# A change to a kernel

A Trainium2 kernel in Tile for eight cores. Each change is traced through the code before it is run; then its result is given, and at the end why.

## The inputs

From the reference program:

~~~python
D_MODEL = 1024
BATCH = 1
SEQ = 1024
DEPTH = 2
GRID_W = 64
CTX_LEN = 256
HEAD_DIM = 64
EPS = 1e-6
NEG_INF = -1e30
A_HEADS = 8
A_KV_HEADS = 2
A_GROUP = A_HEADS // A_KV_HEADS
A_WINDOW = 128
A_BLOCK = 128
A_WIDTH = A_HEADS * HEAD_DIM
A_KV_WIDTH = A_KV_HEADS * HEAD_DIM
ROPE_BASE = 10000.0
B_GROUPS = 4
B_WIDTH = B_GROUPS * HEAD_DIM
CONV_W = 3
R_HEADS = 4
R_WIDTH = R_HEADS * HEAD_DIM
R_CHUNK = 128
F_GROUPS = 4
F_WIDTH = F_GROUPS * HEAD_DIM
N_BRANCH = 4
IN_NAMES = ("a_q", "a_k", "a_v", "a_z", "b_u", "b_b", "b_c", "b_z", "r_q", "r_k", "r_v", "r_z", "f_u", "f_z", "merge")
IN_SIZES = (A_WIDTH, A_KV_WIDTH, A_KV_WIDTH, A_WIDTH, B_WIDTH, B_WIDTH, B_WIDTH, B_WIDTH,
            R_WIDTH, R_WIDTH, R_WIDTH, R_WIDTH, F_WIDTH, F_WIDTH, N_BRANCH * D_MODEL)
IN_WIDTH = sum(IN_SIZES)
CTX_KV_NAMES = ("a_k", "a_v", "r_k", "r_v")
kernel_name = "hybrid_gated_branch_diffusion_trunk"
_drawn_inputs = setup_float32
def setup_float32(seed: int = 0) -> dict:
    key = jax.random.key(0)
    ks = jax.random.split(key, 18)
    f32 = jnp.float32
    def nrm(k, shape, scale):
        return jax.random.normal(k, shape, f32) * scale
    decay_base = jnp.log(2.0 ** (5.0 + jnp.arange(R_HEADS, dtype=f32)) - 1.0)
    return {
        "x": nrm(ks[0], (BATCH, SEQ, D_MODEL), 1.0),
        "c": nrm(ks[1], (BATCH, D_MODEL), 1.0),
        "ctx": nrm(ks[2], (BATCH, CTX_LEN, D_MODEL), 1.0),
        "c_ctx": nrm(ks[3], (D_MODEL,), 1.0),
        "w_ada": nrm(ks[4], (DEPTH, D_MODEL, 3 * D_MODEL), 0.5 * D_MODEL ** -0.5),
        "b_ada": nrm(ks[5], (DEPTH, 3 * D_MODEL), 0.02),
        "norm_pre": 1.0 + nrm(ks[6], (DEPTH, D_MODEL), 0.05),
        "norm_post": 1.0 + nrm(ks[7], (DEPTH, D_MODEL), 0.05),
        "w_in": nrm(ks[8], (DEPTH, D_MODEL, IN_WIDTH), D_MODEL ** -0.5),
        "attn_sink": nrm(ks[9], (DEPTH, A_HEADS), 0.5),
        "conv_w": nrm(ks[10], (DEPTH, CONV_W, B_WIDTH), CONV_W ** -0.5),
        "conv_b": nrm(ks[11], (DEPTH, B_WIDTH), 0.02),
        "ret_decay": decay_base + nrm(ks[12], (DEPTH, 2, R_HEADS), 0.1),
        "w_o_attn": nrm(ks[13], (DEPTH, A_WIDTH, D_MODEL), A_WIDTH ** -0.5),
        "w_o_conv": nrm(ks[14], (DEPTH, B_WIDTH, D_MODEL), B_WIDTH ** -0.5),
        "w_o_ret": nrm(ks[15], (DEPTH, R_WIDTH, D_MODEL), R_WIDTH ** -0.5),
        "w_o_fourier": nrm(ks[16], (DEPTH, F_WIDTH, D_MODEL), F_WIDTH ** -0.5),
        "w_out": nrm(ks[17], (DEPTH, D_MODEL, D_MODEL), D_MODEL ** -0.5),
    }
def setup_float32(seed=0):
    import zlib
    import numpy as np
    out = dict(_drawn_inputs(seed))
    spreads = {}
    factors = {'norm_post': 2.73, 'attn_sink': 8.0, 'conv_b': 8.0}
    for name, (base, spread) in spreads.items():
        noise = np.random.default_rng([zlib.crc32(name.encode()), seed]).standard_normal(out[name].shape)
        drawn = base * np.exp(spread * noise) if base else spread * noise
        out[name] = __import__('jax').numpy.asarray(drawn.astype(out[name].dtype))
    for name, factor in factors.items():
        out[name] = (out[name] * factor).astype(out[name].dtype)
    return out
def setup_inputs():
    return {k: jnp.asarray(v).astype(jnp.bfloat16) for k, v in setup_float32(0).items()}
~~~

## The kernel

This version passes the check below. Parts that the changes do not touch are left out, as marked.

~~~python
import numpy as np
import ml_dtypes
import concourse.bass as bass
import concourse.tile as tile
from concourse import mybir
F32 = mybir.dt.float32
BF16 = mybir.dt.bfloat16
I32 = mybir.dt.int32
AF = mybir.ActivationFunctionType
ALU = mybir.AluOpType
AX = mybir.AxisListType
GROUPS = [list(range(8))]
RING = 8
EPS = 1e-6
BIG_NEG = -1e30
R8 = ("core_a", "core_b", "hbm")
OFF = dict(a_q=0, a_kv=512, a_z=768, b_u=1280, b_b=1536, b_c=1792, b_z=2048,
           r_q=2304, r_k=2560, r_v=2816, r_z=3072, f_u=3328, f_z=3584, merge=3840)
def input_shard_spec():
    return {
        "x": (None, R8, None),
        "ctx": (None, R8, None),
        "w_ada": (None, None, R8),
        "b_ada": (None, R8),
        "w_o_attn": (None, None, R8),
        "w_o_conv": (None, None, R8),
        "w_o_ret": (None, None, R8),
        "w_o_fourier": (None, None, R8),
    }
T1 = {}
_o = 0
for _n, _w in (("cos", 128), ("sin", 128), ("eD", 256), ("mD", 256), ("eDc", 128), ("mDc", 128), ("exi", 256),
               ("mask", 256), ("dft", 2048), ("dftc", 128)):
    T1[_n] = (_o, _w)
    _o += _w
T1W = _o
T1S = 1280
T2 = {}
_o = 0
for _n, _w in (("eU", 16), ("mU", 16), ("ekw", 2), ("ekc", 4), ("halo", 4)):
    T2[_n] = (_o, _w)
    _o += _w
T2W = _o
def _tables():
    t1 = np.zeros((8, 128, T1W), np.float64)
    t2 = np.zeros((8, 128, T2W), np.float64)
    p = np.arange(128)
    inv = 10000.0 ** (-np.arange(0, 32, 2) / 32.0)
    for c in range(8):
        def put1(name, v):
            o, w = T1[name]
            t1[c][:, o:o + w] = np.asarray(v).reshape(-1, w) if np.ndim(v) > 1 else v
        q = p[:, None]
        j = p[None, :]
        m = np.zeros((128, 256))
        m[:, 0:128] = np.where((j >= q) & (c > 0), 0.0, BIG_NEG)
        m[:, 128:256] = np.where((j <= q) & (c < 7), 0.0, BIG_NEG)
        put1("mask", m)
        n = 128 * c + p
        row, col = n // 64, n % 64
        d = p % 64
        a, half, i = d // 32, (d % 32) // 16, d % 16
        pos = np.where(a[:, None] == 0, row[None, :], col[None, :])
        ang = pos * inv[i][:, None]
        put1("cos", np.cos(ang))
        put1("sin", np.sin(ang) * np.where(half == 0, -1.0, 1.0)[:, None])
        dft = np.zeros((128, 8, 256))
        for s in range(8):
            nn = 128 * s + p
            ph = 2 * np.pi * ((nn[:, None] * n[None, :]) % 1024) / 1024
            dft[:, s, 0:128] = np.cos(ph)
            dft[:, s, 128:256] = -np.sin(ph)
        put1("dft", dft.reshape(128, 2048))
        nc_ = 32 * c + np.arange(32)
        dc = np.zeros((128, 2, 64))
        for k in range(2):
            nn = 128 * k + p
            ph = 2 * np.pi * ((nn[:, None] * nc_[None, :]) % 256) / 256
            dc[:, k, 0:32] = 2 * np.cos(ph)
            dc[:, k, 32:64] = -2 * np.sin(ph)
        put1("dftc", dc.reshape(128, 128))
        def put(name, v):
            o, w = T2[name]
            t2[c][:, o:o + w] = np.asarray(v).reshape(-1, w) if np.ndim(v) > 1 else v
        s = np.arange(8)
        eU = np.stack([np.maximum(128 * (c - 1 - s), 0), np.maximum(128 * (s - c - 1), 0)])
        mU = np.stack([(s < c) * 1.0, (s > c) * 1.0])
        put("eU", eU.reshape(-1))
        put("mU", mU.reshape(-1))
        put("ekw", np.stack([127 - p, p], 1))
        jj = np.stack([p, 128 + p], 1)
        put("ekc", np.concatenate([255 - jj + 128 * c, jj + 128 * (7 - c)], 1))
        mm, cc = p[:, None], p[None, :]
        put1("eD", np.concatenate([np.maximum(cc - mm, 0), np.maximum(mm - cc, 0)], 1))
        put1("mD", np.concatenate([(cc >= mm) * 1.0, (mm >= cc) * 1.0], 1))
        ii = nc_[None, None, :]
        j3 = jj[:, :, None]
        put1("eDc", np.stack([np.maximum(ii - j3, 0), np.maximum(j3 - ii, 0)], 1).reshape(128, -1))
        put1("mDc", np.stack([(ii >= j3) * 1.0, (j3 >= ii) * 1.0], 1).reshape(128, -1))
        put1("exi", np.concatenate([p + 1, 128 - p]))
        put("halo", np.array([c > 0, c < 7, c > 0, c < 7]) * 1.0)
    k = np.arange(64)
    ph = 2 * np.pi * ((k[:, None] * k[None, :]) % 64) / 64
    z = np.zeros((64, 64))
    cd = np.block([[np.cos(ph), z], [z, np.cos(ph)]]) / 256
    sd = np.block([[np.sin(ph), z], [z, np.sin(ph)]]) / 256
    bones = np.block([[np.ones((64, 64)), z], [z, np.ones((64, 64))]]) / 64
    ind = np.zeros((128, 128))
    for t in range(4):
        ind[t, 32 * t:32 * t + 32] = 1
    cb = np.concatenate([np.eye(128), cd, sd, bones, np.ones((128, 128)) / 1024, ind, np.roll(np.eye(128), 64, 0)], 1)
    cf = np.concatenate([np.eye(128), bones], 1)
    bf = ml_dtypes.bfloat16
    return t1.astype(bf), t2.astype(np.float32), cb.astype(bf), cf.astype(np.float32)
def kernel(tc, ins, outs):
    nc = tc.nc
    t1_np, t2_np, cb_np, cf_np = _tables()
    t1_d = nc.inline_tensor(t1_np, name="tab_core_bf")
    t2_d = nc.inline_tensor(t2_np, name="tab_core_f32")
    cb_d = nc.inline_tensor(cb_np, name="tab_const_bf")
    cf_d = nc.inline_tensor(cf_np, name="tab_const_f32")
    pid = nc.partition_id()
    prev = (pid + 7) % 8
    nxt = (pid + 1) % 8
    colw = (pid + pid // 2 + (pid + 3) // 8 + ((pid + 2) // 8) * 2 + (pid + 1) // 8) * 256
    import contextlib
    with contextlib.ExitStack() as es:
        cpool = es.enter_context(tc.sbuf_pool(name="const", bufs=1))
        apool = es.enter_context(tc.sbuf_pool(name="act", bufs=1))
        wpool = es.enter_context(tc.sbuf_pool(name="wts", bufs=1))
        tpool = es.enter_context(tc.sbuf_pool(name="tmp", bufs=2))
        psum = es.enter_context(tc.psum_pool(name="ps", bufs=1))
        def pj():
            return psum.tile([128, 512], F32, name="pj", bufs=2)
        def ax(dt=F32):
            return psum.tile([128, 512 if dt == F32 else 1024], dt, name="ax" if dt == F32 else "axb", tag="ax", bufs=2)
        def sc():
            return psum.tile([128, 1024], F32, name="sc", bufs=2)
        warm = cpool.tile([128, 4], F32, name="warm")
        nc.vector.memset(warm[:], 1.0)
        nc.scalar.activation(warm[:, 1:2], warm[:, 0:1], AF.Tanh)
        cT = cpool.tile([128, 2, 8], BF16, name="cT")
        nc.sync.dma_start(out=cT[:, 0, :], in_=ins["c"][0, :].rearrange("(p j) -> p j", j=8))
        nc.sync.dma_start(out=cT[:, 1, :], in_=ins["c_ctx"][:].rearrange("(p j) -> p j", j=8))
        def ring(name):
            return wpool.tile([128, 2048], BF16, name=name, tag="ring", bufs=RING)
        def load_ada(l):
            src = ins["w_ada"][l].rearrange("(p j) c -> p j c", j=8)
            r = []
            for hf in range(2):
                t = ring("wada")[:, 0:1536].rearrange("p (j c) -> p j c", j=4)
                nc.sync.dma_start(out=t, in_=src[:, 4 * hf:4 * hf + 4, :])
                r.append(t)
            return r
        rdec = cpool.tile([128, 16], BF16, name="rdec")
        nc.sync.dma_start(out=rdec[:], in_=ins["ret_decay"][:, :, :].rearrange("l d h -> (l d h)").partition_broadcast(128))
        wada = [load_ada(0), None]
        xrow = apool.tile([128, 1024], BF16, name="xrow", tag="kwc")
        crow = apool.tile([32, 1024], BF16, name="crow", tag="th")
        cb = cpool.tile([128, 896], BF16, name="cb")
        nc.scalar.dma_start(out=cb[:], in_=cb_d[:, :])
        nc.scalar.dma_start(out=xrow[:], in_=ins["x"][0])
        nc.scalar.dma_start(out=crow[:], in_=ins["ctx"][0])
        def load_bada(l):
            t = tpool.tile([1, 384], BF16, name="bada", tag=("rot", "bada1")[l], bufs=1)
            nc.sync.dma_start(out=t[:], in_=ins["b_ada"][l, :].unsqueeze(0))
            return t
        bada = [load_bada(0), None]
        def pace(dma, trigger):
            tc.add_manual_dep(dma.ins, trigger.ins.name, mybir.DependencyInfo(mybir.DependencyClass.Sync, mybir.DependencyReason.DATA),
                              reason="weights behind the exchange")
        vrow = cpool.tile([48, 128], BF16, name="vrow")
# ... lines 173 to 176 left out
        t1 = cpool.tile([128, T1W], BF16, name="t1")
        t2 = cpool.tile([128, T2W], F32, name="t2")
        cf = cpool.tile([128, 128], F32, name="cf")
        sinkr = cpool.tile([1, 16], BF16, name="sinkr")
        sinkc = cpool.tile([4, 2], BF16, name="sinkc")
        def load_tables1():
            nc.sync.dma_start(out=t2[:], in_=t2_d[bass.ds(pid, 1)].squeeze(0))
            nc.sync.dma_start(out=t1[:, 0:T1S], in_=t1_d[bass.ds(pid, 1)].squeeze(0)[:, 0:T1S])
        def load_tables2(trigger):
                r = nc.sync.dma_start(out=cf[:], in_=cf_d[:, 128:256])
                pace(r, trigger)
                nc.sync.dma_start(out=sinkr[:], in_=ins["attn_sink"][:, :].rearrange("l h -> (l h)").unsqueeze(0))
                for b in range(2):
                    nc.sync.dma_start(out=sinkc[2 * b:2 * b + 2, :], in_=ins["attn_sink"][0, :].rearrange("(g u b) -> b u g", u=2, b=2)[b])
        def load_tables3():
            return nc.sync.dma_start(out=t1[:, T1S:T1W], in_=t1_d[bass.ds(pid, 1)].squeeze(0)[:, T1S:T1W])
        ident = cb[:, 0:128]
        cd_t, sd_t = cb[:, 128:256], cb[:, 256:384]
# ... lines 195 to 199 left out
        onesrow = cpool.tile([1, 128], BF16, name="onesrow")
        nc.vector.memset(onesrow[:], 1.0)
        def t1s(name):
            o, w = T1[name]
            return t1[:, o:o + w]
        def t2s(name):
            o, w = T2[name]
            return t2[:, o:o + w]
        def wchunk(l, off):
            t = ring("wc")[:].rearrange("p (k c) -> p k c", k=8)
            d = nc.sync.dma_start(out=t, in_=ins["w_in"][l].rearrange("(k p) c -> p k c", p=128)[:, :, bass.ds(off, 256)])
            return t, d
        W = [dict() for _ in range(2)]
        P1 = ("a_kv", "r_k", "r_v", "f_u", "b_u", "b_c", "r_q")
        def load_p1(l, names):
            first = None
            for n in names:
                W[l][n], d = wchunk(l, colw if n == "col" else OFF[n])
                first = first or d
            return first
        def load_wm(l, j):
            t = ring("wm")[:].rearrange("p (k i c) -> p k i c", k=8, i=2)
            src = ins["w_in"][l].rearrange("(k p) c -> p k c", p=128)
            first = None
            for i in range(2):
                d = nc.sync.dma_start(out=t[:, :, i, :], in_=src[:, :, bass.ds(pid * 128 + (OFF["merge"] + 1024 * (2 * j + i)), 128)])
                first = first or d
            W[l].setdefault("m", []).append(t)
            return first
        def load_out(l, trigger=None):
            w = W[l]
            first = None
            wo = wpool.tile([128, 10, 128], BF16, name="wo", bufs=1)
            for n, o, m in (("w_o_attn", 0, 4), ("w_o_conv", 4, 2), ("w_o_ret", 6, 2), ("w_o_fourier", 8, 2)):
                d = nc.sync.dma_start(out=wo[:, o:o + m, :], in_=ins[n][l].rearrange("(t p) c -> p t c", p=128))
                first = first or d
            after = contextlib.ExitStack()
# ... lines 237 to 241 left out
            for j in range(4):
                t = ring("wout")[:].rearrange("p (k c) -> p k c", k=2)
                nc.sync.dma_start(out=t, in_=ins["w_out"][l].rearrange("(k p) c -> p k c", p=128)[:, 2 * j:2 * j + 2, :])
                w["out"].append(t)
            after.close()
        load_p1(0, P1[0:2])
        load_tables1()
        cf32 = cpool.tile([128, 16], F32, name="cf32")
        cth = cpool.tile([128, 16], F32, name="cth")
        csil = cpool.tile([128, 2, 8], BF16, name="csil")
# ... lines 252 to 255 left out
        lgB = cpool.tile([128, 16], F32, name="lgB")
        tA = cpool.tile([128, 16], F32, name="tA")
        tB = cpool.tile([128, 16], F32, name="tB")
        nc.vector.tensor_scalar(out=tA[:], in0=rdec[:], scalar1=-1.0, scalar2=None, op0=ALU.mult)
        nc.vector.tensor_tensor(out=tA[:], in0=tA[:], in1=rdec[:], op=ALU.min)
        with tc.issue_after(cth_i.ins):
            ex_i = nc.scalar.activation(tB[:], tA[:], AF.Exp)
        with tc.issue_after(ex_i.ins):
            ln_i = nc.scalar.activation(tB[:], tB[:], AF.Ln, bias=1.0)
        with tc.issue_after(ln_i.ins):
            nc.scalar.activation(warm[:, 2:3], warm[:, 0:1], AF.Sqrt)
        nc.vector.tensor_scalar(out=tA[:], in0=rdec[:], scalar1=0.0, scalar2=None, op0=ALU.min)
        nc.vector.tensor_tensor(out=lgB[:], in0=tA[:], in1=tB[:], op=ALU.subtract)
        modc = cpool.tile([128, 2, 24, 2], F32, name="modc")
        modin = cpool.tile([128, 2, 6], F32, name="modin")
        modr = [cpool.tile([128, 8, 6], F32, name=f"modr{l}") for l in range(2)]
        def buffers_a(l):
            n = 160 if l == 0 else 128
            b = dict(hTall=apool.tile([128, 8, 8 * n], BF16, name="hTall", tag="big"),
                     r2=apool.tile([128, 8, 2 * n], BF16, name="r2"),
                     g1ca=apool.tile([128, 8, 264], BF16, name="g1ca"),
                     g1xa=apool.tile([128, 8, 768], BF16, name="g1xa"))
            if l == 0:
                b["mod0"] = modr[0]
            return b
        def buffers_b(l):
            n = 160 if l == 0 else 128
            b = dict(ysB=apool.tile([128, 8, 6 * n], BF16, name="ysB"),
                     ysA=apool.tile([128, 8, 4 * n], BF16, name="ysA", tag="g1xa"),
                     tot0=apool.tile([128, 8, 64], BF16, name="tot0"),
                     tot64=apool.tile([128, 8, 64], BF16, name="tot64"))
            if l == 0:
                b["mod1"] = modr[1]
                b["tot128"] = apool.tile([128, 8, 32], BF16, name="tot128")
            return b
        class Exchange:
            def __init__(self, outs_):
                self.b = outs_
                self.es = contextlib.ExitStack()
                self.cc = self.es.enter_context(tc.collective(replica_groups=GROUPS, shared_outs=[t[:] for t in outs_.values()], sems=len(outs_)))
                self.n = 0
            def send(self, name, src, **kw):
                t = self.b[name]
                sem = self.cc.sems[self.n]
                self.n += 1
                inc = self.cc.remote_dma_broadcast_einops(t[:], src, remote_sem=sem, **(kw or dict(repeat="R p f -> S p R f" if len(src.shape) == 2 else "R p k f -> S p R (k f)")))
                self.cc.wait_inc(sem, inc, acquire=[t[:]])
                return t
            def close(self):
                self.es.close()
        X = Exchange(buffers_a(0))
        def ada(l):
            ps = pj()
            for t in range(3):
                for j in range(8):
                    nc.tensor.matmul(ps[:, 2 * t:2 * t + 2], lhsT=wada[l][j // 4][:, j % 4, t * 128:(t + 1) * 128], rhs=csil[:, :, j],
                                     start=(j == 0), stop=False)
                nc.tensor.matmul(ps[:, 2 * t:2 * t + 2], lhsT=bada[l][:, t * 128:(t + 1) * 128], rhs=onesrow[:, 0:2],
                                 start=False, stop=True)
            nc.vector.tensor_copy(out=modin[:, l], in_=ps[:, 0:6])
            X.send(f"mod{l}", modin[:, l])
        xT = apool.tile([128, 8, 160], F32, name="xT", bufs=1)
        for hf in range(2):
# ... lines 319 to 322 left out
        cps = psum.tile([128, 1024], BF16, name="pjb", tag="pj", bufs=2)
# ... lines 324 to 326 left out
        sq = apool.tile([128, 8, 160], BF16, name="sq", tag="ctall")
# ... lines 328 to 331 left out
        vcol = cpool.tile([128, 48], F32, name="vcol")
        nc.vector.tensor_copy(out=vcol[:], in_=vps[:, 0:48])
        ada(0)
        d_i = load_p1(0, P1[2:3])
        pace(d_i, X.cc.last_trigger)
        with tc.issue_after(d_i.ins):
            load_p1(0, P1[3:4])
            load_p1(0, P1[4:] + ("col",))
        smod = cpool.tile([128, 2, 8, 2], F32, name="smod")
        gmod = cpool.tile([128, 2, 8, 2], F32, name="gmod")
        def mods(l):
            nc.vector.tensor_copy(out=modc[:, l].rearrange("p g c -> p (g c)"), in_=modr[l][:].rearrange("p r f -> p (r f)"))
            nc.vector.scalar_tensor_tensor(out=smod[:, l], in0=modc[:, l, 8:16, :], scalar=1.0,
                                           in1=vcol[:, l * 8:l * 8 + 8].unsqueeze(2).to_broadcast([128, 8, 2]),
                                           op0=ALU.add, op1=ALU.mult)
            nc.vector.tensor_tensor(out=gmod[:, l], in0=modc[:, l, 16:24, :],
                                    in1=vcol[:, 16 + l * 8:16 + l * 8 + 8].unsqueeze(2).to_broadcast([128, 8, 2]), op=ALU.mult)
        mods(0)
        lgP = cpool.tile([128, 2, 2, 2], F32, name="lgP")
        lgBv = lgB[:].rearrange("p (l d h) -> p l d h", l=2, d=2)
        sm = cpool.tile([128, 2, 56], F32, name="sm")
# ... lines 353 to 355 left out
        XI = cpool.tile([128, 2, 2, 2, 128], BF16, name="XI")
        DT = cpool.tile([128, 2, 4, 128], BF16, name="DT")
        DTc = cpool.tile([128, 4, 64], BF16, name="DTc")
        def decay_logs():
            lv = lgB[:].rearrange("p (l d a b) -> p l d a b", l=2, d=2, a=2)
            for l in range(2):
                for b in range(2):
                    nc.vector.tensor_copy(out=lgP[b * 64:(b + 1) * 64, l], in_=lv[b * 64:(b + 1) * 64, l, :, :, b])
# ... lines 364 to 377 left out
        def decay_big(l):
            eng = nc.vector if l == 0 else nc.gpsimd
            exi = t1s("exi").rearrange("p (d n) -> p d n", d=2)
            eD = t1s("eD").rearrange("p (d n) -> p d n", d=2)
# ... lines 382 to 385 left out
            ed = apool.tile([128, 2, 4, 128], F32, name="ed", tag=("th", "Uw")[l])
            for d in range(2):
                for h in range(4):
                    nc.scalar.activation(ed[:, d, h], eD[:, d], AF.Exp, scale=lgBv[:, l, d, h:h + 1])
                eng.tensor_tensor(out=ed[:, d], in0=ed[:, d], in1=mD[:, d, :].unsqueeze(1).to_broadcast([128, 4, 128]), op=ALU.mult)
            eng.tensor_tensor(out=DT[:, l], in0=ed[:, 0], in1=ed[:, 1], op=ALU.add)
            if l == 0:
                edc = apool.tile([128, 2, 4, 64], F32, name="edc", tag="Uw")
                eDc = t1s("eDc").rearrange("p (d n) -> p d n", d=2)
                mDc = t1s("mDc").rearrange("p (d n) -> p d n", d=2)
                for d in range(2):
                    for h in range(4):
                        nc.scalar.activation(edc[:, d, h], eDc[:, d], AF.Exp, scale=lgBv[:, 0, d, h:h + 1])
                    eng.tensor_tensor(out=edc[:, d], in0=edc[:, d], in1=mDc[:, d, :].unsqueeze(1).to_broadcast([128, 4, 64]), op=ALU.mult)
                eng.tensor_tensor(out=DTc[:], in0=edc[:, 0], in1=edc[:, 1], op=ALU.add)
        def rstd_from(ps_ap, shape, eps, name):
            v = tpool.tile(shape, F32, name=name + "v", tag="rsv", bufs=1)
            y = tpool.tile(shape, F32, name=name + "y", tag="rsy", bufs=1)
            t = tpool.tile(shape, F32, name=name + "t", tag="rst", bufs=1)
# ... lines 405 to 414 left out
        def rstd_sqrt(ms_ap, n, eps, name):
            y = tpool.tile([128, 160], F32, name=name, tag="rsq", bufs=2)
            nc.scalar.activation(y[:, 0:n], ms_ap, AF.Sqrt, bias=epsc[eps])
            nc.vector.reciprocal(out=y[:, 0:n], in_=y[:, 0:n])
            return y
        epsc = {}
        for ec, ev in enumerate((EPS, 16 * EPS)):
            e_t = cpool.tile([128, 1], F32, name=f"eps{ec}")
            nc.vector.memset(e_t[:], ev)
            epsc[ev] = e_t[:]
        def ms_matmul(sq, n):
            ms = ax()
            for t in range(8):
                nc.tensor.matmul(ms[:, 0:n], lhsT=ones_b, rhs=sq[:, t, 0:n], start=(t == 0), stop=(t == 7))
            return ms[:, 0:n]
        def new_sq():
            return apool.tile([128, 8, 160], BF16, name="sq", tag="ctall", bufs=1)
        SHUF = [(i + 16) % 32 for i in range(32)]
        def rope(dsts, src, T):
            rot = tpool.tile([128, 6, 128], BF16, name="rot", bufs=1)
            m1 = tpool.tile([128, 6, 128], BF16, name="rm1", bufs=1)
            nc.vector.stream_shuffle(out=rot[:, 0:T], in_=src, mask=SHUF)
            nc.vector.tensor_tensor(out=m1[:, 0:T], in0=src, in1=t1s("cos").unsqueeze(1).to_broadcast([128, T, 128]), op=ALU.mult)
            nc.vector.tensor_tensor(out=rot[:, 0:T], in0=rot[:, 0:T], in1=t1s("sin").unsqueeze(1).to_broadcast([128, T, 128]), op=ALU.mult)
            for dst, a, b in dsts:
                nc.vector.tensor_tensor(out=dst, in0=m1[:, a:b], in1=rot[:, a:b], op=ALU.add)
        for l in range(2):
            upd = l == 0
            NR = 160 if upd else 128
            w = W[l]
            rs = rstd_sqrt(ms_matmul(sq, 160), 160, EPS, "pre")
            hT = apool.tile([128, 8, 160], BF16, name="hT", bufs=1)
            xn = apool.tile([128, 8, 160], F32, name="xn", tag="Uw", bufs=1)
            for eng, a, b in ((nc.gpsimd, 6, 8), (nc.vector, 0, 3), (nc.vector, 3, 6)):
                eng.tensor_tensor(out=xn[:, a:b], in0=xT[:, a:b], in1=rs[:].unsqueeze(1).to_broadcast([128, b - a, 160]), op=ALU.mult)
            tmpc = tpool.tile([128, 8, 32], F32, name="tmpc", bufs=1)
            nc.vector.tensor_tensor(out=tmpc[:], in0=xn[:, :, 128:160], in1=smod[:, l, :, 1:2].to_broadcast([128, 8, 32]), op=ALU.mult)
            nc.vector.tensor_tensor(out=hT[:, :, 128:160], in0=tmpc[:], in1=modc[:, l, 0:8, 1:2].to_broadcast([128, 8, 32]), op=ALU.add)
            for t in range(8):
                if t % 3 != 2:
                    h_i = nc.scalar.activation(hT[:, t, 0:128], xn[:, t, 0:128], AF.Identity, scale=smod[:, l, t, 0:1], bias=modc[:, l, t, 0:1])
                else:
                    nc.vector.tensor_scalar(out=hT[:, t, 0:128], in0=xn[:, t, 0:128], scalar1=smod[:, l, t, 0:1],
                                            scalar2=modc[:, l, t, 0:1], op0=ALU.mult, op1=ALU.add)
            with tc.issue_after(h_i.ins):
                nc.scalar.activation(warm[:, 1:2], warm[:, 0:1], AF.Exp)
            hTall = X.send("hTall", hT[:, :, 0:NR])
            if l == 0:
                load_tables2(X.cc.last_trigger)
            else:
                wm_late = X.cc.last_trigger
            def proj(wt, n=NR):
                ps = pj()
                for c in range(2):
                    for k in range(8):
                        nc.tensor.matmul(ps[:, c * n:(c + 1) * n], lhsT=wt[:, k, c * 128:(c + 1) * 128], rhs=hT[:, k, 0:n], start=(k == 0), stop=(k == 7))
                return ps[:, 0:2 * n].rearrange("p (c n) -> p c n", c=2)
            NT = 8 if upd else 6
            man = contextlib.ExitStack()
            man.enter_context(tc.manual_schedule(engines={mybir.EngineType.PE, mybir.EngineType.Activation, mybir.EngineType.DVE, mybir.EngineType.Pool}))
            g1c = apool.tile([128, 264], BF16, name="g1c")
            ctv = g1c[:, 0:256].rearrange("p (y n) -> p y n", y=8)
            kr_in = apool.tile([128, 5, 128], BF16, name="kr_in")
            avr = apool.tile([128, 128], BF16, name="avr")
            g1x = apool.tile([128, 768], BF16, name="g1x")
            rkT = apool.tile([128, 2, 128], BF16, name="rkT")
# ... lines 481 to 489 left out
            rvT = apool.tile([128, 2, 128], BF16, name="rvT")
# ... lines 491 to 495 left out
            fuT = apool.tile([128, 2, 128], BF16, name="fuT")
# ... lines 497 to 500 left out
            bu = apool.tile([128, 2, 160], BF16, name="bu")
# ... lines 502 to 506 left out
            cu = apool.tile([128, 2, 130], F32, name="cu")
            cuc = apool.tile([128, 2, 34], F32, name="cuc")
# ... lines 509 to 511 left out
            if upd:
                nc.vector.tensor_tensor(out=cuc[:, :, 1:33], in0=ps[:, :, 128:160], in1=bu[:, :, 128:160], op=ALU.mult)
                nc.vector.tensor_copy(out=g1c[:, 260:264].rearrange("p (e t) -> p t e", e=2), in_=cuc[:, :, 1:33:31])
            else:
                nc.vector.memset(g1c[:, 260:264], 0.0)
                nc.vector.memset(g1c[:, 192:256], 0.0)
            g1ca = X.send("g1ca", g1c[:])
            tp = ax(BF16)
            for i, src in enumerate((rkT[:, 0], rkT[:, 1], rvT[:, 0], rvT[:, 1], avr[:], fuT[:, 0], fuT[:, 1])):
                nc.tensor.transpose(tp[:, i * 128:(i + 1) * 128], src, ident)
            rkr = apool.tile([128, 256], BF16, name="rkr")
            rvr = apool.tile([128, 256], BF16, name="rvr")
            kw = apool.tile([128, 2, 256], BF16, name="kw")
# ... lines 525 to 532 left out
            rqc = apool.tile([128, 2, 32], BF16, name="rqc")
# ... lines 534 to 543 left out
            nc.vector.tensor_copy(out=uv[64:128], in_=upv[64:128, :, 64:128])
            g1xa = X.send("g1xa", g1x[:])
            if l == 0:
                d_i = load_tables3()
                pace(d_i, X.cc.last_trigger)
                with tc.issue_after(d_i.ins):
                    load_wm(l, 0)
            else:
                d_i = load_wm(1, 1)
                pace(d_i, X.cc.last_trigger)
            q_ro = apool.tile([128, 6, 128], BF16, name="q_ro")
            rope([(q_ro[:, 4:6], 0, 2)], kr_in[:, 3:5], 2)
            cv = apool.tile([128, 2, 160], F32, name="cv", tag="yr")
            parts = [(cu, 128, 0)] + ([(cuc, 32, 128)] if upd else [])
            def convcol(wi, t):
                return vcol[:, 32 + l * 6 + wi * 2 + t:33 + l * 6 + wi * 2 + t]
# ... lines 560 to 564 left out
            p2 = apool.tile([128, 8, 2, NR], BF16, name="p2", tag="p2")
            chunks = [(0, 64), (64, 64)] + ([(128, 32)] if upd else [])
            def col_chunk(r0, wd):
                for c in range(2):
                    ps = pj()
                    for k in range(8):
                        nc.tensor.matmul(ps[:, 0:8 * wd], lhsT=w["col"][:, k, c * 128:(c + 1) * 128], rhs=hav[:, :, k, r0:r0 + wd],
                                         start=(k == 0), stop=(k == 7))
                    nc.scalar.copy(p2[:, :, c, r0:r0 + wd], ps[:, 0:8 * wd].rearrange("p (s n) -> p s n", s=8))
            if l == 0:
                decay_big(0)
            qxi = apool.tile([128, 2, 2, 128], BF16, name="qxi")
            for d in range(2):
                nc.vector.tensor_tensor(out=qxi[:, d], in0=q_ro[:, 4:6], in1=XI[:, l, d], op=ALU.mult)
            sT = apool.tile([128, 4, 128], BF16, name="sT")
            sTv = sT[:].rearrange("p (a b) n -> p a b n", a=2)
            DTv = DT[:, l].rearrange("p (a b) n -> p a b n", a=2)
            for b in range(2):
                P = slice(b * 64, (b + 1) * 64)
# ... lines 584 to 588 left out
            ctall = apool.tile([128, 8, 256], BF16, name="ctall")
            def ctxT(y, kt):
                return ctall[:, y, kt * 128:(kt + 1) * 128]
            kall = apool.tile([128, 640], BF16, name="kall")
            ksw = apool.tile([128, 640], BF16, name="ksw")
            vall = apool.tile([128, 5, 128], BF16, name="vall")
            rkc = apool.tile([128, 2, 256], BF16, name="rkc")
            rvc = apool.tile([128, 2, 256], BF16, name="rvc")
# ... lines 597 to 606 left out
            kwc = apool.tile([128, 2, 2, 256], BF16, name="kwc")
# ... lines 608 to 636 left out
            Uw = apool.tile([128, 9, 256], BF16, name="Uw")
# ... lines 638 to 640 left out
            nc.vector.tensor_copy(out=kall[:, 256:384], in_=g1x[:, 0:128])
            for eng, a, b in ((nc.gpsimd, 5, 8), (nc.vector, 0, 5)):
                eng.tensor_tensor(out=Uw[:, a:b].rearrange("p s (a e) -> p s a e", a=4),
                                  in0=g1xa[:, a:b, 512:768].rearrange("p s (a e) -> p s a e", a=4),
                                  in1=wU[:, l, a:b].rearrange("p s a d -> p s (a d)").unsqueeze(3).to_broadcast([128, b - a, 4, 64]), op=ALU.mult)
# ... lines 646 to 648 left out
            if upd:
                col_chunk(*chunks[2])
            r2 = X.send("r2", p2[:].rearrange("p s c n -> p s (c n)"), rearrange="R p S f -> S p R f")
            r2_i = X.cc.last_trigger
            if l == 0:
                d_i = load_wm(l, 1)
                pace(d_i, r2_i)
                with tc.issue_after(d_i.ins):
                    wada[1] = load_ada(1)
                    bada[1] = load_bada(1)
                    load_out(l)
                    load_p1(1, P1 + ("col",))
            else:
                load_out(l, r2_i)
            th = apool.tile([128, 4, 1280], BF16, name="th")
            cols = [0, 512, 1024]
            def gate(r0, wd, c0, units=range(4)):
                n = 8 * wd
                for i in units:
                    ps = pj()
                    for k in range(8):
                        nc.tensor.matmul(ps[:, 0:n], lhsT=w["m"][i // 2][:, k, i % 2, :], rhs=hav[:, :, k, r0:r0 + wd], start=(k == 0), stop=(k == 7))
                    nc.scalar.activation(th[:, i, c0:c0 + n], ps[:, 0:n], AF.Tanh, scale=0.5)
# ... lines 672 to 682 left out
            Rt = apool.tile([128, 2, 2, 64], BF16, name="Rt")
# ... lines 684 to 687 left out
            rope([(q_ro[:, 0:4], 0, 4)], r2v[:, 0:4, 0:128], 4)
            qc = r2v[:, 0:4, 128:160] if upd else None
            bb = r2v[:, 8:10]
            ys = apool.tile([128, 10, 160], BF16, name="ys")
            zs = apool.tile([128, 10, 160], BF16, name="zs")
            for a, b, o in ((10, 16, 4), (4, 8, 0)):
                n = b - a
                th_ = tpool.tile([128, 6, 160], BF16, name="zth", bufs=1)
# ... lines 696 to 702 left out
            if upd:
                sTc = apool.tile([128, 4, 64], BF16, name="sTc")
                sTcv = sTc[:].rearrange("p (a b) n -> p a b n", a=2)
                DTcv = DTc[:].rearrange("p (a b) n -> p a b n", a=2)
                for b in range(2):
                    P = slice(b * 64, (b + 1) * 64)
# ... lines 709 to 716 left out
            for h in range(4):
                a, b = h // 2, h % 2
                P = slice(b * 64, (b + 1) * 64)
# ... lines 720 to 726 left out
            yr = apool.tile([128, 2, 160], F32, name="yr")
# ... lines 728 to 733 left out
            y2 = apool.tile([128, 2, 160], BF16, name="y2")
# ... lines 735 to 748 left out
            PQ = apool.tile([128, 2, 256], BF16, name="PQ")
            nc.scalar.copy(PQ[:], fp[:].rearrange("p (c n) -> p c n", c=2))
            if upd:
                fuc = apool.tile([128, 2, 256], BF16, name="fuc")
# ... lines 753 to 763 left out
                PQc = apool.tile([128, 2, 64], BF16, name="PQc")
# ... lines 765 to 771 left out
                    nc.tensor.matmul(fov[:, ct, 128:160], lhsT=cd_t, rhs=PQc[:, ct, 0:32], start=True, stop=False)
                    nc.tensor.matmul(fov[:, ct, 128:160], lhsT=sd_t, rhs=PQc[:, ct, 32:64], start=False, stop=True)
            nc.vector.tensor_tensor(out=ys[:, 8:10, 0:NR], in0=fov[:, :, 0:NR], in1=zs[:, 8:10, 0:NR], op=ALU.mult)
            pool_es.close()
            X.close()
            X = Exchange(buffers_b(l))
            ysB = X.send("ysB", ys[:, 4:10, 0:NR])
            def softmax_T(s_ps, n, kts, dst):
                nm = tpool.tile([128, 1], F32, name="nm", bufs=4)
                nc.vector.tensor_reduce(out=nm[:], in_=s_ps, op=ALU.max, axis=AX.X, negate=True)
                p = tpool.tile([128, 641], BF16, name="p", bufs=2)
                ss = tpool.tile([128, 1], F32, name="ss", bufs=4)
                nc.scalar.activation(p[:, 0:n], s_ps, AF.Exp, bias=nm[:], accum_out=ss[:])
                nc.vector.reciprocal(out=ss[:], in_=ss[:])
                pn = tpool.tile([128, 256], BF16, name="pn", bufs=1)
                nc.vector.tensor_scalar(out=pn[:, 0:n - 1], in0=p[:, 0:n - 1], scalar1=ss[:], scalar2=None, op0=ALU.mult)
                pt = ax(BF16)
                for kt in range(kts):
                    nc.tensor.transpose(pt[:, kt * 128:(kt + 1) * 128], pn[:, kt * 128:(kt + 1) * 128], ident)
                return pt
            if upd:
                qcc = apool.tile([128, 4, 32], BF16, name="qcc")
                nc.vector.tensor_copy(out=qcc[:], in_=qc)
                oc = ax()
                for g in range(2):
                    P = slice(g * 64, (g + 1) * 64)
                    s_ps = sc()
                    for b in range(2):
                        B = slice(b * 64, (b + 1) * 64)
                        kk = kall if b == g else ksw
                        nc.tensor.matmul(s_ps[B, 0:256], lhsT=qcc[B, 2 * g:2 * g + 2, :].rearrange("p u n -> p (u n)"), rhs=kk[B, 384:640], start=True, stop=True)
                    nc.tensor.matmul(s_ps[:, 256:257], lhsT=ind, rhs=sinkc[:, g:g + 1], start=True, stop=True)
                    pt = softmax_T(s_ps[:, 0:257], 257, 2, None)
                    pTc = tpool.tile([128, 5, 128], BF16, name="pT", bufs=2)
                    nc.vector.tensor_copy(out=pTc[:, 0:2], in_=pt[:, 0:256].rearrange("p (k n) -> p k n", k=2))
                    for b in range(2):
                        for kt in range(2):
                            nc.tensor.matmul(oc[b * 64:(b + 1) * 64, g * 64:(g + 1) * 64], lhsT=vall[:, 3 + kt, P], rhs=pTc[:, kt, b * 64:(b + 1) * 64],
                                             start=(kt == 0), stop=(kt == 1))
                nc.vector.tensor_tensor(out=ys[:, 0:4, 128:160], in0=oc[:, 0:128].rearrange("p (t n) -> p t n", t=4),
                                        in1=zs[:, 0:4, 128:160], op=ALU.mult)
            for t in range(4):
                orw = tpool.tile([128, 128], BF16, name="orw", bufs=2)
                for b in range(2):
                    h = 2 * t + b
                    g = h // 4
                    B = slice(b * 64, (b + 1) * 64)
                    G = slice(g * 64, (g + 1) * 64)
                    kk = kall if b == g else ksw
                    s_ps = sc()
                    sc_i = nc.tensor.matmul(s_ps[:, 0:512], lhsT=q_ro[B, t, :], rhs=kk[B, 0:512], start=True, stop=False)
                    if h == 1:
                        first_sc = sc_i
                    nc.tensor.matmul(s_ps[:, 0:256], lhsT=ident, rhs=t1s("mask"), start=False, stop=True)
                    nc.tensor.matmul(s_ps[:, 512:640], lhsT=q_ro[B, t, :], rhs=kk[B, 512:640], start=True, stop=True)
                    nc.tensor.matmul(s_ps[:, 640:641], lhsT=onesrow[:], rhs=sinkr[:, l * 8 + h:l * 8 + h + 1], start=True, stop=True)
                    nm = tpool.tile([128, 1], F32, name="nm", bufs=4)
                    nc.vector.tensor_reduce(out=nm[:], in_=s_ps[:, 0:641], op=ALU.max, axis=AX.X, negate=True)
                    p = tpool.tile([128, 641], BF16, name="p", bufs=2)
                    ss = tpool.tile([128, 1], F32, name="ss", bufs=4)
                    nc.scalar.activation(p[:], s_ps[:, 0:641], AF.Exp, bias=nm[:], accum_out=ss[:])
                    pt = ax(BF16)
                    for kt in range(5):
                        nc.tensor.transpose(pt[:, kt * 128:(kt + 1) * 128], p[:, kt * 128:(kt + 1) * 128], ident)
                    pT = tpool.tile([128, 5, 128], BF16, name="pT", bufs=2)
                    ptv = pt[:, 0:640].rearrange("p (k n) -> p k n", k=5)
                    if b == 0:
                        nc.vector.tensor_copy(out=pT[:], in_=ptv)
                    else:
                        nc.scalar.copy(pT[:], ptv)
                    nc.vector.reciprocal(out=ss[:], in_=ss[:])
                    o_ps = ax()
                    for kt in range(5):
                        nc.tensor.matmul(o_ps[:, 0:64], lhsT=pT[:, kt], rhs=vall[:, kt, G], start=(kt == 0), stop=(kt == 4))
                    nc.vector.tensor_scalar(out=orw[:, B], in0=o_ps[:, 0:64], scalar1=ss[:], scalar2=None, op0=ALU.mult)
                ot = ax(BF16)
                nc.tensor.transpose(ot[:, 0:128], orw[:], ident)
                nc.vector.tensor_tensor(out=ys[:, t, 0:128], in0=ot[:, 0:128], in1=zs[:, t, 0:128], op=ALU.mult)
            ysA = X.send("ysA", ys[:, 0:4, 0:NR])
            if l == 0:
                ada(1)
                mods(1)
                with tc.issue_after(z_i.ins):
                    decay_small(1)
                    decay_big(1)
            yav = ysA[:].rearrange("p s (t n) -> p s t n", t=4)
            ybv = ysB[:].rearrange("p s (t n) -> p s t n", t=6)
            totT = apool.tile([128, 8, 160], BF16, name="totT")
            def branch(i, lo, hi, r0, wd, c0, dst):
                n = 8 * wd
                ps = pj()
                for t in range(lo, hi):
                    src = yav[:, :, t, r0:r0 + wd] if t < 4 else ybv[:, :, t - 4, r0:r0 + wd]
                    nc.tensor.matmul(ps[:, 0:n], lhsT=w["o"][:, t, :], rhs=src, start=(t == lo), stop=(t == hi - 1))
                nc.vector.scalar_tensor_tensor(out=dst, in0=th[:, i, c0:c0 + n], scalar=1.0, in1=ps[:, 0:n], op0=ALU.add, op1=ALU.mult)
            def merge_b(r0, wd, c0):
                n = 8 * wd
                for i, lo, hi in ((1, 4, 6), (2, 6, 8), (3, 8, 10)):
                    branch(i, lo, hi, r0, wd, c0, th[:, i, c0:c0 + n])
                nc.vector.tensor_tensor(out=th[:, 1, c0:c0 + n], in0=th[:, 1, c0:c0 + n], in1=th[:, 2, c0:c0 + n], op=ALU.add)
                nc.vector.tensor_tensor(out=th[:, 1, c0:c0 + n], in0=th[:, 1, c0:c0 + n], in1=th[:, 3, c0:c0 + n], op=ALU.add)
            with tc.issue_after(first_sc.ins):
                gate(0, 64, 0, range(2, 4))
                gate(64, 64, 512)
            merge_b(0, 64, 0)
            merge_b(64, 64, 512)
            if upd:
                gate(128, 32, 1024)
                merge_b(128, 32, 1024)
            for (r0, wd), c0 in zip(chunks, cols):
                n = 8 * wd
                branch(0, 0, 4, r0, wd, c0, th[:, 0, c0:c0 + n])
                tot = tpool.tile([128, 512], BF16, name="tot", bufs=2)
                nc.vector.tensor_tensor(out=tot[:, 0:n], in0=th[:, 0, c0:c0 + n], in1=th[:, 1, c0:c0 + n], op=ALU.add)
                dst = X.send(f"tot{r0}", tot[:, 0:n].rearrange("p (s f) -> p s f", s=8), rearrange="R p S f -> S p R f")
                nc.vector.tensor_copy(out=totT[:, :, r0:r0 + wd], in_=dst[:])
            X.close()
            if upd:
                X = Exchange(buffers_a(1))
            else:
                X = Exchange(dict(oall=apool.tile([128, 8, 1024], BF16, name="oall", tag="big")))
            s_i = nc.scalar.activation(warm[:, 3:4], totT[:, 0, 0:1], AF.Sqrt, scale=0.0, bias=1.0)
            sq = new_sq()
            yg = apool.tile([128, 8, 160], F32, name="yg", tag="Uw", bufs=1)
            for t0, tn in ((0, 3), (3, 3), (6, 2)):
                ps = pj()
                for t in range(tn):
                    for k in range(8):
                        nc.tensor.matmul(ps[:, t * NR:(t + 1) * NR], lhsT=w["out"][k // 2][:, k % 2, (t0 + t) * 128:(t0 + t + 1) * 128],
                                         rhs=totT[:, k, 0:NR], start=(k == 0), stop=(k == 7))
                pv = ps[:, 0:tn * NR].rearrange("p (t n) -> p t n", t=tn)
                with tc.issue_after(s_i.ins):
                    nc.scalar.activation(sq[:, t0:t0 + tn, 0:NR], pv, AF.Square)
                for t in range(tn):
                    if t0 + t < 5:
                        with tc.issue_after(s_i.ins):
                            nc.scalar.activation(yg[:, t0 + t, 0:128], pv[:, t, 0:128], AF.Copy, scale=gmod[:, l, t0 + t, 0:1])
                    else:
                        nc.vector.tensor_scalar(out=yg[:, t0 + t, 0:128], in0=pv[:, t, 0:128], scalar1=gmod[:, l, t0 + t, 0:1], scalar2=None, op0=ALU.mult)
                if upd:
                    nc.vector.tensor_tensor(out=yg[:, t0:t0 + tn, 128:160], in0=pv[:, :, 128:160],
                                            in1=gmod[:, l, t0:t0 + tn, 1:2].to_broadcast([128, tn, 32]), op=ALU.mult)
            rs = rstd_sqrt(ms_matmul(sq, NR), NR, 16 * EPS, "post")
            if not upd:
                xo = apool.tile([128, 8, 128], BF16, name="xo", tag="kw")
            else:
                sq = new_sq()
            for eng, a, b in ((nc.gpsimd, 6, 8), (nc.vector, 0, 3), (nc.vector, 3, 6)):
                eng.tensor_tensor(out=yg[:, a:b, 0:NR], in0=yg[:, a:b, 0:NR], in1=rs[:, 0:NR].unsqueeze(1).to_broadcast([128, b - a, NR]), op=ALU.mult)
                dst = xT if upd else xo
                eng.tensor_tensor(out=dst[:, a:b, 0:NR], in0=xT[:, a:b, 0:NR], in1=yg[:, a:b, 0:NR], op=ALU.add)
            if upd:
                for a, b in ((0, 3), (3, 6), (6, 8)):
                    nc.scalar.activation(sq[:, a:b], xT[:, a:b], AF.Square)
        op_ = ax(BF16)
        for t in range(8):
            nc.tensor.transpose(op_[:, t * 128:(t + 1) * 128], xo[:, t, :], ident)
        orow = apool.tile([128, 1024], BF16, name="orow", tag="kwc")
        nc.vector.tensor_copy(out=orow[:, 0:512], in_=op_[:, 0:512])
        nc.scalar.copy(orow[:, 512:1024], op_[:, 512:1024])
        oall = X.send("oall", orow[:])
        X.close()
        ov = outs[0][0].rearrange("(r p) f -> p r f", r=8)
        for i in range(4):
            eng = nc.sync if i % 2 == 0 else nc.scalar
            eng.dma_start(out=ov[:, 2 * i:2 * i + 2, :], in_=oall[:, 2 * i:2 * i + 2, :])
~~~

## The check

Each version is built for the chip and then run in the instruction-level simulator with its race detector on. The run must end, and the outputs must be finite and agree with the reference within bounds. A version can fail by a data race, a semaphore race, a deadlock, NaN or inf, wrong values, a read of memory that it has not written, or a refusal by the build. The simulator fills memory that was never written with NaN and refuses most reads of bytes that still belong to an earlier tile. Tile gives a tile its slot at its first write; tiles of one tag take their slots in the order in which the code first writes them, while other ready work may be reordered; a deadlock over slots is found when the kernel is built.

## Change 1, to the kernel above

~~~diff
--- before.py
+++ after.py
@@ -3,6 +3,7 @@
 import concourse.bass as bass
 import concourse.tile as tile
 from concourse import mybir
+from concourse.libnrt import TRN2_NUM_CORES_PER_NODE, PhysicalAddress, get_dma_mask_from_physical, logical_to_physical_core_id
 F32 = mybir.dt.float32
 BF16 = mybir.dt.bfloat16
 I32 = mybir.dt.int32
@@ -929,9 +930,18 @@
         orow = apool.tile([128, 1024], BF16, name="orow", tag="kwc")
         nc.vector.tensor_copy(out=orow[:, 0:512], in_=op_[:, 0:512])
         nc.scalar.copy(orow[:, 512:1024], op_[:, 512:1024])
-        oall = X.send("oall", orow[:])
+        oall = X.b["oall"]
+        for arm in tc.SwitchCoreId([mybir.EngineType.Pool], n=256):
+            chip = arm.logical - arm.logical % 8
+            par = arm.node_id_4 & 1
+            dst = PhysicalAddress.from_phys(logical_to_physical_core_id(chip % TRN2_NUM_CORES_PER_NODE, par, trn_type="TRN2"))
+            mask = get_dma_mask_from_physical(arm.pa.phys, dst.phys)
+            X.cc.remote_dma(oall[:, arm.logical % 8, :], orow[:], remote_sem=X.cc.sems[0], pid=dst.pnc, routing_id=dst.rid, dma_engine_mask=mask)
+            if arm.logical % 8 == 0:
+                X.cc.wait_inc(X.cc.sems[0], 96, acquire=[oall[:]])
         X.close()
         ov = outs[0][0].rearrange("(r p) f -> p r f", r=8)
-        for i in range(4):
-            eng = nc.sync if i % 2 == 0 else nc.scalar
-            eng.dma_start(out=ov[:, 2 * i:2 * i + 2, :], in_=oall[:, 2 * i:2 * i + 2, :])
+        with tc.If(pid == 0):
+            for i in range(4):
+                eng = nc.sync if i % 2 == 0 else nc.scalar
+                eng.dma_start(out=ov[:, 2 * i:2 * i + 2, :], in_=oall[:, 2 * i:2 * i + 2, :])
~~~

### Trace

**Step 1: the hunks in order.**
Hunk 1 imports `TRN2_NUM_CORES_PER_NODE`, `PhysicalAddress`, `get_dma_mask_from_physical` and `logical_to_physical_core_id`.
Hunk 2a replaces `X.send("oall", orow[:])` by `oall = X.b["oall"]`, a lookup of the tile of shape [128, 8, 1024] BF16, tag "big".
Hunk 2b adds `tc.SwitchCoreId([...Pool], n=256)`. Each arm issues one `X.cc.remote_dma` into `oall[:, arm.logical % 8, :]`, incrementing `X.cc.sems[0]`.
Hunk 2c adds a wait, `X.cc.wait_inc(X.cc.sems[0], 96, acquire=[oall[:]])`, only in arms with `arm.logical % 8 == 0`.
Hunk 2d puts the four output DMAs under `tc.If(pid == 0)`. No new tile, PSUM bank or pool tag appears.

**Step 2: names and the semaphore index.**
In the last trip `upd` is false, so `X = Exchange(dict(oall=...))`. That gives `X.b["oall"]` and `sems=len(outs_)`, which is 1, so `sems[0]` exists. `send` would have taken `sems[self.n]` with `self.n` at 0, the same semaphore. `self.n` now stays 0, and no later line uses it before `X.close()`. The lookup names the same tile that the old `send` returned.

**Step 3: source and shapes.**
`orow` is [128, 1024] BF16 in SBUF. Its two halves are written by `nc.vector.tensor_copy(out=orow[:, 0:512], ...)` and `nc.scalar.copy(orow[:, 512:1024], ...)`, so all 1024 columns exist before the send. The destination slice is [128, 1024], with equal element count and dtype. Both sides are SBUF, so the ban on DMA access to PSUM is not touched. Does Pool wait for both writers? The remote DMA names `orow[:]` in traced code, so the tile dependency covers both copies.

**Step 4: which slice each core writes.**
Logical core 0 writes `oall[:, 0, :]`, core 3 writes `oall[:, 3, :]`, and core 7 writes `oall[:, 7, :]`. The eight 2048-byte spans per partition are disjoint and fill the 16384 bytes. The old path used "R p f -> S p R f", with the sender as the middle index. The output view `"(r p) f -> p r f"` with r=8 expects the same order. For id 11 the arm computes `chip` = 11 - 3 = 8 and slice 3, so arms beyond the first chip follow the same rule. The order of rows is unchanged.

**Step 5: which core receives.**
`chip = arm.logical - arm.logical % 8` is the first logical core of the group, 0 for ids 0 to 7. `chip % TRN2_NUM_CORES_PER_NODE` keeps it inside one node, and `par` passes the node's parity to the physical mapping. The target is intended to be logical core 0 of the group, the core whose arm waits and whose `pid == 0` admits the output. Could the mapping name another core? The helper's body is not printed. Both ends go through physical ids: `arm.pa.phys` for the sender and `dst.phys` for the target. No printed line contradicts the intent.

**Step 6: does 96 match the increments?**
Eight senders target one semaphore. If each added 16, the total would be 128, and a wait at 96 could pass with two slices missing. Is 16 the right amount here? The Trainium skill's DMA page explains that each participating engine posts its own +1 to the semaphore, and that an ordinary SWDGE copy uses all sixteen. Here an explicit `dma_engine_mask` is passed, computed from the sender and target pair, so the number of engines can depend on the route.

The broadcast likewise uses `inc` returned by its call instead of a fixed 128. A sum of 96 fits four senders on the target's die with 16 engines and four across the die boundary with 8: 64 + 32 = 96. It also fits a uniform 12. That division is an inference, since the mask helper is not printed. The constant is not the naive 8 x 16 = 128, which indicates a count taken from the masks. Neither a shortfall (hang) nor an excess (early wait) can be established. This remains an open risk.

**Step 7: early arrival in a recycled slot.**
`oall` has tag "big", shared with `hTall`. `hTall` is read through `hav` in `gate` and `col_chunk`. Could core 7 write core 0's slot while core 0 still reads `hTall` there? The Exchange declares `shared_outs=[t[:] for t in outs_.values()]` on entry to `tc.collective`, and the new send goes through the same `X.cc`. The ready exchange therefore belongs to the collective object. `oall` is still declared there, before the final `orow` work. The `remote_dma` body is unseen, but the call keeps that route.

**Step 8: removed waits.**
Old cores 1 to 7 waited for all eight slices before reading `oall`. Now their arms issue a send and no wait. Do they read `oall` anywhere? The only readers are the DMAs, inside `tc.If(pid == 0)`, so the unfilled `oall` on cores 1 to 7 is never read. On core 0 the wait carries `acquire=[oall[:]]`, and the sync and scalar DMAs read that tile later in traced order. The page on DMA ordering in the Trainium skill requires a completion semaphore rather than queue order between DMAs. This acquire supplies it if the count is right.

**Step 9: can core 0 block itself?**
Core 0's arm issues its own DMA first and then waits on Pool. Peers need nothing from that wait in order to send. No added line makes a peer wait on core 0's completion. After it come only `X.close()` and the conditional output, so no printed cycle appears.

**Step 10: outputs of the other cores.**
`eng.dma_start(out=ov[...])` previously ran on all eight cores and now runs on one. On cores 1 to 7 `outs[0]` receives nothing. If those buffers are compared separately, they hold NaN fill. The input specification shards inputs, but no printed line says whether the output is taken from one core or from each. The full [1024, 1024] result is present on core 0: `i` = 0 stores r 0 and 1, `i` = 1 stores 2 and 3, `i` = 3 stores 6 and 7. Within core 0 coverage is complete.

**Step 11: neighbours and legality.**
Pool's preceding work is the elementwise `eng.tensor_tensor` on 6:8, feeding `xo`. The transposes consume `xo` and the copies consume `op_`, so the send is downstream of it. The output DMAs stay on sync and scalar and move SBUF to DRAM. No new operand touches PSUM from Pool. The transpose hazards do not arise, since `nc.tensor.transpose` is a PE operation and no DMA transpose is present.

**Step 12: weighing.**
No certain fault follows from the printed lines. The riskiest access is the read of `oall` on core 0, closed by `wait_inc(..., 96, acquire=[oall[:]])` if the masks sum to 96. Next is the unwritten output on seven cores, which matters only if those copies are compared and would appear as NaN. The per-route masks and non-naive count favour a consistent protocol. The forecast is a pass, with substantial uncertainty.

Verdict before the run: it passes the check (chance of passing: 60 in 100).

### Result

The version passed the check.

## Why change 1 passed

A near version read memory that it had not written, or went out of bounds:

~~~text
concourse.bass_interp.WorkerFailure: Worker process crashed during simulation: 4 (exit code 1), 7 (exit code 1)
Worker 4 raised RuntimeError: Attempt to read data for sbuf tensor oall_2328 (id: 290) accessed memory that's potentially conflicting with
- hTall_1395 (line 275, id: 185)
(The other workers' errors are in this exception's `raised`, and on stderr.)
~~~

From that version to this one:

~~~diff
--- before.py
+++ after.py
@@ -942,5 +942,6 @@
         X.close()
         ov = outs[0][0].rearrange("(r p) f -> p r f", r=8)
-        for i in range(4):
-            eng = nc.sync if i % 2 == 0 else nc.scalar
-            eng.dma_start(out=ov[:, 2 * i:2 * i + 2, :], in_=oall[:, 2 * i:2 * i + 2, :])
+        with tc.If(pid == 0):
+            for i in range(4):
+                eng = nc.sync if i % 2 == 0 else nc.scalar
+                eng.dma_start(out=ov[:, 2 * i:2 * i + 2, :], in_=oall[:, 2 * i:2 * i + 2, :])
~~~

The easiest place to break was the final read of `oall`. Each arm pushes `orow` to `dst`, built from `chip`, the group's first logical id, and only the arm with `arm.logical % 8 == 0` announces 96. On the other seven cores nothing ever fills `oall`. Its tag is "big", the tag of `hTall`.

In the near version the four output DMAs ran on every core. Workers 4 and 7 crashed, and worker 4's message names the pair: a read of `oall_2328` met bytes still belonging to `hTall_1395`. Worker 7's cause is likely the same. The rule, a refusal to read an earlier tile's bytes, comes from the message and the check. `with tc.If(pid == 0):` is the only differing line besides the indentation, and it leaves the read to the core that receives.

On core 0 `wait_inc` executes nothing itself. It declares the count, and later accesses to `oall` wait for it. The DMAs come after the join, so they wait for the largest announced count, 96. The run met that count without a hang or a race report. How the masks make up 96, an average of 12 per sender, is not printed.

The trace in hindsight. The forecast was right. Step 8 decided it: the only readers of `oall` stand inside `tc.If(pid == 0)`, so the unfilled tile on cores 1 to 7 is not read. Step 9 is false in "then waits on Pool": by default the declaration puts no instruction on Pool and holds no engine, and the output DMAs carry the wait.

The split "64 + 32 = 96" in step 6 adds up but is a guess; the pass shows that 96 works in the simulator, not how it is divided. Steps 5 and 7 rested on helper and collective code that is not printed. The result settles the doubt of step 10: the check accepts an output stored by core 0 alone.

To carry over. When an all-core broadcast becomes a gather to one core, check that every later read of the destination tile is confined to that core, since on the others its slot may still belong to an earlier tile of the tag. Also check that this core's declared count covers all senders.
